# A change to a kernel

A Trainium2 kernel in raw Bass. Each change is traced through the code before it is run; then its result is given, and at the end why.

## The inputs

From the reference program:

~~~python
D_MODEL = 1024
BATCH = 1
SEQ = 512
DEPTH = 1
MIX_WIDTH = D_MODEL
POOL_WIDTH = D_MODEL // 4
POOL_WINDOWS = (2, 4, 8, 16)
POOL_GROUP = POOL_WIDTH // len(POOL_WINDOWS)
HEAD_DIM = 64
ATTN_WIDTH = MIX_WIDTH - POOL_WIDTH
N_HEADS = ATTN_WIDTH // HEAD_DIM
DILATED_CONFIGS = ((128, 1), (512, 4), (2048, 16))
BLOCK = 128
ROPE_THETA = 10000.0
IN_WIDTH = POOL_WIDTH + 3 * ATTN_WIDTH
_FF_RAW = -(-8 * D_MODEL // 3)
D_FF = ((_FF_RAW + 255) // 256) * 256
EPS = 1e-6
CHUNK = 64
Q_BLOCK = 128
H_DIFF = 4
H_FOX = 6
H_CHUNK = 6
N_PREV_CHUNKS = 8
REL_CLIP = 128
D_FF_2 = 2816
CONV_WIDTH = 3
PLE_DIM = 256
NEG_INF = -1e30
W_DIFF = H_DIFF * HEAD_DIM
W_FOX = H_FOX * HEAD_DIM
W_CHUNK = H_CHUNK * HEAD_DIM
MIX_WIDTH_2 = W_DIFF + W_FOX + W_CHUNK
IN_SIZES = (W_DIFF,) * 5 + (W_FOX,) * 3 + (H_FOX,) + (W_CHUNK,) * 3
IN_COLS = sum(IN_SIZES)
IN_SPLITS = tuple(int(c) for c in np.cumsum(IN_SIZES)[:-1])
_drawn_inputs = setup_inputs
def setup_inputs(seed=0):
    out = dict(first_inputs(seed))
    for name, value in second_inputs(seed + 1).items():
        if name != "x":
            out[name + "_2"] = value
    return out
def setup_inputs(seed=0):
    import zlib
    import numpy as np
    out = dict(_drawn_inputs(seed))
    spreads = {}
    factors = {'qk_gain_2': 3.888,
     'lam_params_2': 8.0,
     'subln_gain_2': 5.3,
     'rel_bias_2': 8.0,
     'conv_b_2': 6.306,
     'ln_ple_2': 38.568,
     'ln_ffn_2': 3.699}
    for name, (base, spread) in spreads.items():
        noise = np.random.default_rng([zlib.crc32(name.encode()), seed]).standard_normal(out[name].shape)
        drawn = base * np.exp(spread * noise) if base else spread * noise
        out[name] = __import__('jax').numpy.asarray(drawn.astype(out[name].dtype))
    for name, factor in factors.items():
        out[name] = (out[name] * factor).astype(out[name].dtype)
    return out
~~~

## The kernel

This version passes the check below. Parts that the changes do not touch are left out, as marked.

~~~python
from contextlib import ExitStack
import numpy as np
import concourse.bass as bass
from concourse import mybir
P = 128
S = 512
T = S // P
D = 1024
KB = D // P
FF = 2816
MT = FF // P
HD = 64
EPS = 1e-6
ROOT = 1.0 / 32
CW = 256
RB = 2
CHUNK = KB * CW
QUARTER = CHUNK // 4
KIB = 1024
HALF = 256
# ... lines 21 to 33 left out
KH = KB // 2
# ... lines 35 to 37 left out
POOL_PARTS = 4
OUT_ORDER = ((1, 2, 0, 3), (1, 2, 3, 0))
# ... lines 40 to 51 stand in the diff
    return 3 * p + (k + 1)
def norm_steps(b):
# ... lines 54 to 74 left out
    return sum(w for _, w in columns(chunk))
# ... lines 76 to 90 left out
        self.at, self.early = {}, early
# ... lines 92 to 94 left out
    def add(self, n, *steps):
        self.at.setdefault(n, []).extend(steps)
# ... lines 97 to 99 left out
    slots, first = Slots({k for k, chunk in enumerate(chunks) if chunk[0] == "d"}), {}
    n = loads = 0
    for k, chunk in enumerate(chunks):
        first[k] = n
# ... lines 104 to 112 left out
        for half in range(1 if chunk[0] == "pool" else 2):
# ... lines 114 to 156 left out
    at = -1
    for n, (m, t) in enumerate(units):
        at = max(at + 1, ready[m // 2])
# ... lines 160 to 223 left out
def two_blocks_kernel(nc, A, out):
# ... lines 225 to 229 left out
    N_OUT, N_DOWN, N_UP = D // (RB * P), MT // RB, 2 * (MT // 2)
    C_OUT1 = 2 * PAIRS + 1
    C_UP1 = C_OUT1 + N_OUT
    C_DOWN1 = C_UP1 + 4
# ... lines 234 to 240 stand in the diff
    G_OUT1 = n1.n["product"] - 2 * T
    G_UP1 = G_OUT1 + T * N_OUT
    G_DOWN1 = G_UP1 + 8
    G_MIX2 = G_DOWN1 + T * N_DOWN
# ... lines 245 to 251 stand in the diff
        pass
    mixers = []
    for b, (cnt, steps, chunks, units, c0, norm) in enumerate(((n1, steps1, chunks1, units1, 0, 0),
                                                               (n2, steps2, chunks2, units2, C_MIX2, 2))):
        m = Mixer()
        m.b, m.cnt, m.steps, m.chunks, m.c0, m.norm = b, cnt, steps, chunks, c0, norm
        m.c_out, m.st0 = ((C_OUT1, 0), (C_OUT2, N_OUT + N_DOWN))[b]
# ... lines 259 to 263 left out
        for k, chunk in enumerate(chunks):
            for half in range(1 if chunk[0] == "pool" else 2):
                m.load_at[k, half] = len(m.loads)
                m.loads.append((k, KH * half, KB if chunk[0] == "pool" else KH))
                last = ("poolproj", k, 1, POOL_PARTS - 1) if chunk[0] == "pool" else ("proj", k, half, T - 1)
# ... lines 269 to 298 left out
        m.bank, m.returned, given = {}, {}, []
# ... lines 300 to 317 left out
        first = (C_UP1, C_UP2)[b]
# ... lines 319 to 339 left out
        first = (9, 7, 4, 0)[t]
        return slice(first, first + t + 1)
    with ExitStack() as ctx:
        def sb(name, shape, dt=F32):
            return ctx.enter_context(nc.sbuf_tensor(name, shape, dt))
        def sem(name):
            return ctx.enter_context(nc.semaphore(name))
        x = sb("x", [P, T, D])
        h_hi = sb("h_hi", [P, KB, S], F32R)
        h_lo = sb("h_lo", [P, KB, S], F32R)
        w_raw = sb("w_raw", [P, 2, CHUNK])
        w_hi = sb("w_hi", [P, 2, CHUNK], F32R)
        w_lo = sb("w_lo", [P, 2, CHUNK], F32R)
# ... lines 353 to 377 left out
        ps = ctx.enter_context(nc.psum_tensor("ps", [P, 8, 512], F32))
        def at(name, kib, shape, dt=F32):
            assert kib * KIB + int(np.prod(shape[1:])) * 4 <= arena_kib * KIB, name
            return nc.alloc_sbuf_tensor_at(name, shape, dt, offset=arena_start + int(kib * KIB))
        hid = at("hid", 0, [P, MT, S])
# ... lines 383 to 387 left out
        act_gate = at("act_gate", 80, [P, 2, S])
        act_val = at("act_val", 84, [P, 2, S])
# ... lines 390 to 399 left out
        w_sum = [at(f"w_sum{i}", kib, [P, KH, P]) for i, kib in enumerate((56, 58, 104, 106))]
        p1, p35, p5 = (at(name, kib, [P, 2, HALF]) for name, kib in (("p1", 88), ("p35", 90), ("p5", 92)))
# ... lines 402 to 407 stand in the diff
        out_hi = [[at(f"out_hi{b}{j}", kib, [P, RB, S], F32R) for j, kib in enumerate(((24, 58), (24, 20))[b])] for b in range(2)]
        out_lo = [[at(f"out_lo{b}{j}", kib, [P, RB, S], F32R) for j, kib in enumerate(((66, 62), (28, 36))[b])] for b in range(2)]
# ... lines 410 to 442 left out
        lo_done = sem("lo_done")
        products_done = sem("products_done")
# ... lines 445 to 456 left out
        h_lo_done = sem("h_lo_done")
# ... lines 458 to 496 left out
        gate_silu = sem("gate_silu")
        gate_tap = sem("gate_tap")
        gate_conv = sem("gate_conv")
        val_tap = sem("val_tap")
        hid_done = sem("hid_done")
        tap_chain = sem("tap_chain")
        small_turned = sem("small_turned")
        pT_done = sem("pT_done")
        conv_cols_done = sem("conv_cols_done")
# ... lines 506 to 511 left out
        piece_lo = sem("piece_lo")
        part_done = sem("part_done")
# ... lines 514 to 519 stand in the diff
        N_CONST, N_HEADS = 11, 4
        def by_cols(slot):
            return [w[:, slot, :].rearrange("p (k n) -> p k n", k=KB) for w in (w_raw, w_hi, w_lo)]
# ... lines 523 to 534 left out
        TOK1, TOK2 = slice(0, HALF), slice(HALF, S)
# ... lines 536 to 541 left out
        def piece_source(name, e):
            return w_sum[int(name[1]) - 1][:, :, :] if name[0] == "S" else block_of(name, e)
        def tokens_of(h, half, tok):
            return h[:, KH * half:KH * half + KH, tok]
        def turned_sum(n):
# ... lines 547 to 552 stand in the diff
            return 8 * j + (16 - 8 * e)
        gate_row = ps[:, 7, :]
        late_gate = ps[:, 3, TOK2]
# ... lines 556 to 560 left out
        def hid_row(n, tok):
            return hid[:, bass.ds(n, 1), tok].rearrange("p o n -> p (o n)")
# ... lines 563 to 600 left out
        def _(sp):
            def load(c, slot, src, rows=False, first=False):
                if not first:
                    sp.wait_ge(lo_done, 4 * (c - 1))
                dst = (by_rows if rows else by_cols)(slot)[0]
                sp.dma_start(dst, src).then_inc(raw_in[slot], 16)
            def cols(w, col):
                return w.rearrange("(k p) n -> p k n", p=P)[:, :, bass.ds(col, CW)]
            def rows(w):
                return w.rearrange("(j k p) n -> j p k n", p=P, k=RB)
            def row_chunks(w, c0, slots_free=((), ())):
                n = w.shape[0] // (RB * P)
                odd = n % 2
                for sem_, value in slots_free[0]:
                    sp.wait_ge(sem_, value)
                if odd:
                    load(c0, c0 % 2, rows(w)[0], rows=True)
                for sem_, value in slots_free[1]:
                    sp.wait_ge(sem_, value)
                with sp.Fori(0, n // 2) as i:
                    for s in range(2):
                        load(2 * i + (c0 + odd + s), (c0 + odd + s) % 2, rows(w)[2 * i + (odd + s)], rows=True)
# ... lines 623 to 632 stand in the diff
                        load(C_UP1 + 2 * i + e, (C_UP1 + e) % 2, cols(w, CW * i))
                for e, w in enumerate((gate, up)):
                    sp.wait_ge(lo_done, 4 * (C_UP1 + e + 3))
                    sp.dma_start(by_cols((C_UP1 + e) % 2)[0], cols(w, 2 * CW)).then_inc(raw_block[e], 16)
                with sp.Fori(1, N_BLOCK // 2) as i:
                    for e, w in enumerate((gate, up)):
                        sp.wait_ge(piece_lo, round_done(2 * i + (e - 2)))
                        sp.wait_ge(w_sums, 8 * i + (4 * e - 4))
                        sp.dma_start(by_cols((C_UP1 + e) % 2)[0], cols(w, CW * i + 2 * CW)).then_inc(raw_block[e], 16)
            def load_projection(mx, n):
                c, (k, kb0, kbs) = mx.c0 + n, mx.loads[n]
                w = A["w_in_2" if mx.b else "w_in"][0].rearrange("(k p) n -> p k n", p=P)[:, kb0:kb0 + kbs, :]
                dst = projection_weights(mx, n)[0]
                if c >= 2:
                    sp.wait_ge(lo_done, 4 * (c - 1))
                at_ = 0
# ... lines 649 to 675 left out
            row_chunks(A["w_down"][0], C_DOWN1,
                       [[(piece_lo, round_done(N_BLOCK - 2 + e)), (w_sums, 4 * (N_BLOCK - 1 + e))] for e in range(2)])
# ... lines 678 to 685 stand in the diff
                (c, half), slot = divmod(j, 2), (C_GATE + j) % 2
                sp.wait_ge(lo_done, 4 * (C_GATE + j - 1))
                sp.dma_start(gate_weights(slot)[0], w[:, KH * half:KH * half + KH, 512 * c:512 * c + 512])\
                    .then_inc(raw_in[slot], 16)
            o = out[0].rearrange("(t p) n -> t p n", p=P)
            for i, (c, t, at_, wide) in enumerate(GATE_PIECES):
                col = slice(512 * c + at_, 512 * c + at_ + wide)
                sp.wait_ge(final_done, i + 1)
                sp.dma_start(o[t, :, col], x[:, t, col]).then_inc(out_in_dram, 16)
            sp.wait_ge(out_in_dram, 16 * len(GATE_PIECES))
        @block.gpsimd
        def _(pool):
            chain = [0]
            def link(ins):
                chain[0] += 1
                ins.then_inc(pool_chain, 1)
                pool.wait_ge(pool_chain, chain[0])
# ... lines 703 to 738 left out
            def mixer(mx):
                for s in mx.steps:
# ... lines 741 to 781 left out
                    elif kind in ("widen", "mean", "pool_d"):
                        m = s[1]
                        u, d, spare = pool_u[:, m, :], pool_d[:, m, :], (pool_d[:, 1, :], pool_u[:, 0, :])[m]
                        if kind == "widen":
                            j = s[2]
                            dst, src = (spare, d)[j % 2], (u, spare, d, spare)[j]
# ... lines 788 to 795 left out
                        elif kind == "mean":
# ... lines 797 to 799 left out
                            pool.wait_ge(lo_done, lo_split[0])
# ... lines 801 to 803 left out
                        else:
                            pool.tensor_tensor(d, d, u, ALU.subtract).then_inc(pool_out, 1)
            def first_weights():
# ... lines 807 to 812 stand in the diff
                def of_load(ins):
                    return ins.then_inc(w_sums, 1)
# ... lines 815 to 839 left out
            for g in range(4):
                low = HD * (g % 2)
# ... lines 842 to 871 left out
            pool.wait_ge(products_done, G_OUT2 + T)
            pool.dma_start(conv_rows[:, 0:3, :], A["conv_w_2"][0].rearrange("j (m q) -> m j q", q=P))\
                .then_inc(conv_in, 16)
            pool.dma_start(conv_rows[:, 3, :], A["conv_b_2"][0].rearrange("(m q) -> m q", q=P)).then_inc(conv_in, 16)
            pool.dma_start(p_tok[:, :, :], A["p_2"][0, 0].rearrange("(t p) n -> p t n", p=P)).then_inc(p_in, 16)
# ... lines 877 to 882 stand in the diff
            of_block = [0]
            def split_hi(c, slot, quarter, free):
                if quarter == 0:
                    act.wait_ge(raw_in[slot], raw_count(c) if isinstance(c, int) else
                                8 * c + (16 - 8 * slot + more_dmas(of_block[0], slot)))
                    if free is not None:
                        act.wait_ge(products_done, free)
                q = slice(QUARTER * quarter, QUARTER * quarter + QUARTER)
                act.activation(w_hi[:, slot, q], w_raw[:, slot, q], ACT.Copy).then_inc(hi_done, 1)
# ... lines 892 to 1045 left out
            def first_rows_hi():
                act.activation(st_hi[:, 0, :, :], hid[:, 0:RB, :], ACT.Copy).then_inc(st_hi_done, 1)
            def block_swiglu():
                def hi(name, e):
                    act.activation(piece(w_hi, name, e), piece_source(name, e), ACT.Copy).then_inc(piece_hi, 1)
                def turned_hi(n):
                    act.activation(turned_sum(n)[0], t_sums[n - 1][:, :, :], ACT.Copy).then_inc(t_hi_done, 1)
                def copy(dst, name, e):
                    act.activation(dst[:, e, :], acc(name, e), ACT.Copy).then_inc(part_copied, 1)
# ... lines 1055 to 1150 left out
                period(N_BLOCK - 2, 0, last=True)
                act.wait_ge(part_done, parts_done(N_BLOCK - 1, 3))
            def conv_swiglu(c0, g0, hid0):
# ... lines 1154 to 1185 stand in the diff
            act.dma_start(gain_row[:, :], bass.AP(A["ln_pre_mix"].tensor, A["ln_pre_mix"].offset, [[D, 1], [1, D]]))\
                .then_inc(gain_in[0], 16)
# ... lines 1188 to 1222 left out
        def _(dve):
            chain = [0]
            def link(ins):
                chain[0] += 1
                ins.then_inc(dve_chain, 1)
                dve.wait_ge(dve_chain, chain[0])
            def split_lo(c, slot, quarter):
                dve.wait_ge(hi_done, 4 * c + (quarter + 1))
                q = slice(QUARTER * quarter, QUARTER * quarter + QUARTER)
                dve.tensor_tensor(w_lo[:, slot, q], w_raw[:, slot, q], w_hi[:, slot, q].bitcast(F32), ALU.subtract).then_inc(lo_done, 1)
# ... lines 1233 to 1377 left out
                dve.tensor_tensor_reduce(out=prob[:, u % NPROB, 0:kn], in0=ps[:, mx.bank["S", m, t], 0:kn], in1=table, scale=-1.0,
                                         scalar=BIG, op0=ALU.add, op1=ALU.min, accum_out=neg_max[:, u % 8:u % 8 + 1])\
# ... lines 1380 to 1472 left out
            def first_rows_lo(st0):
                dve.wait_ge(st_hi_done, st0 + 1)
                dve.tensor_tensor(st_lo[:, 0, :, :], hid[:, 0:RB, :], st_hi[:, 0, :, :].bitcast(F32), ALU.subtract)\
                    .then_inc(st_lo_done, 1)
            def block_swiglu(st0):
                def lo(name, e, count):
                    dve.wait_ge(piece_hi, count)
                    dve.tensor_tensor(piece(w_lo, name, e), piece_source(name, e), piece(w_hi, name, e).bitcast(F32),
                                      ALU.subtract).then_inc(piece_lo, 1)
                def turned_lo(n):
                    hi, low = turned_sum(n)
                    dve.wait_ge(t_hi_done, n)
                    dve.tensor_tensor(low, t_sums[n - 1][:, :, :], hi.bitcast(F32), ALU.subtract).then_inc(t_lo_done, 1)
# ... lines 1486 to 1527 left out
                    dve.tensor_tensor(gate_row[:, TOK1], p1[:, 0, :], acc("C", 0), ALU.add).then_inc(sum_done, 1)
# ... lines 1529 to 1538 left out
                    dve.tensor_tensor(sums_to(p, e, 0, TOK2), acc("A", e), p35[:, e, :], ALU.add).then_inc(sum_done, 1)
# ... lines 1540 to 1558 left out
                    dve.tensor_tensor(sums_to(p + 1, 1 - e, 0, TOK1), p1[:, 1 - e, :], acc("C", 1 - e), ALU.add)\
# ... lines 1560 to 1575 left out
                    dve.tensor_tensor(sums_to(p, e, 1, TOK2), acc("A", e), p5[:, e, :], ALU.add).then_inc(sum_done, 1)
# ... lines 1577 to 1588 left out
                    dve.tensor_tensor(hid_row(p + 4, TOK1), acc("A", e), early_gate, ALU.mult)\
# ... lines 1590 to 1599 left out
                dve.tensor_tensor(hid_row(p + 3, TOK2), acc("A", 1), p35[:, 1, :], ALU.add).then_inc(sum_done, 1)
                gated(p)
                dve.wait_ge(part_done, parts_done(p, 2))
                dve.tensor_tensor(hid_row(p + 4, TOK2), acc("A", 1), p5[:, 1, :], ALU.add).then_inc(sum_done, 1)
                late_gated(p).then_inc(late_gate_read, 1)
                dve.wait_ge(part_done, parts_done(p, 3))
                dve.tensor_tensor(hid_row(p + 4, TOK1), acc("A", 1), early_gate, ALU.mult).then_inc(hid_done, 1)
            def conv_swiglu(c0, g0, st0):
                def taps(dst, m, src, col, ready, count, chain0, done):
                    dve.wait_ge(ready, count)
                    dve.scalar_tensor_tensor(out=dst[:, m, 1:S], in0=src[:, 0:S - 1],
                                             scalar=conv_cols[:, 1, bass.ds(col, 1)], in1=dst[:, m, 1:S],
                                             op0=ALU.mult, op1=ALU.add).then_inc(tap_chain, 1)
                    dve.wait_ge(tap_chain, chain0)
# ... lines 1614 to 1644 stand in the diff
                dve.tensor_tensor(w_lo[:, 0, q], w_raw[:, 0, q], w_hi[:, 0, q].bitcast(F32), ALU.subtract).then_inc(lo_done, 2)
            norm(0, False, 0, [first_weights])
            mixer(mixers[0])
            dve.wait_ge(shared_read, n1.n["shared"])
            dve.wait_ge(lo_done, 4 * (C_OUT1 + 2))
# ... lines 1650 to 1652 left out
            dve.wait_ge(hid_done, MT)
# ... lines 1654 to 1669 left out
            for j in range(GATE_LOADS):
                for t in range(T):
                    if j + 1 < GATE_LOADS:
                        split_lo(C_GATE + j + 1, (C_GATE + j + 1) % 2, t)
                    for i, at_, wide, _ in gate_pieces(j, t):
                        gate, col = sig[:, i % 2, 0:wide], slice(512 * (j // 2) + at_, 512 * (j // 2) + at_ + wide)
# ... lines 1676 to 1680 left out
        def _(pe):
            def products(out_, pairs, first=True, last=True):
                for n, (s_hi, s_lo, m_hi, m_lo) in enumerate(pairs):
                    pe.matmul(out_, s_hi, m_hi, start=first and n == 0, stop=False, skip_group_check=True)
                    pe.matmul(out_, s_hi, m_lo, start=False, stop=False, skip_group_check=True)
                    mm = pe.matmul(out_, s_lo, m_hi, start=False, stop=last and n == len(pairs) - 1,
                                   skip_group_check=True)
                return mm
# ... lines 1689 to 1704 left out
            def turned_projection(bank, m, slot):
                _, hi, lo = by_cols(slot)
                col = slice(P * m, P * m + P)
                return products(ps[:, bank, :], [(hi[:, k, col], lo[:, k, col], h_hi[:, k, :], h_lo[:, k, :])
                                                 for k in range(KB)])
# ... lines 1710 to 1909 left out
            def up_products(c0, b, gate_read, gate0, hid0, small_turns=None):
                def of_half(which, m, half):
                    _, hi, lo = by_cols((c0 + which) % 2)
                    tok, col = slice(256 * half, 256 * half + 256), slice(P * m, P * m + P)
                    for q in range(4):
                        if m == 0 and half == 0:
                            pe.wait_ge(lo_done, 4 * (c0 + which) + q + 1)
                        mm = products(ps[:, 2 * which + m, tok],
# ... lines 1918 to 1920 left out
                def pair(i):
                    for which in range(2):
                        pe.wait_ge(lo_done, 8 * i + 4 * (c0 + which + 1))
                        for m in range(2):
                            if which == 0:
                                pe.wait_ge(gate_read, 2 * i + (gate0 + m - 1))
                            else:
                                pe.wait_ge(hid_done, 2 * i + (hid0 + m - 1))
                            turned_projection(2 * which + m, m, (c0 + which) % 2).then_inc(products_done, 1)
                pe.wait_ge(h_lo_done, T * b + 2)
# ... lines 1931 to 1936 left out
                pe.wait_ge(h_lo_done, T * b + T)
                if small_turns:
                    small_turns()
# ... lines 1940 to 1949 stand in the diff
                hi, lo = piece(w_hi, name, e), piece(w_lo, name, e)
                products(bank, [(hi[:, k, :], lo[:, k, :], rows_hi[:, k, :], rows_lo[:, k, :]) for k in range(KH)],
                         first=first, last=True).then_inc(part_done, 1)
            def of_tokens(half, tok):
                return tokens_of(h_hi, half, tok), tokens_of(h_lo, half, tok)
# ... lines 1955 to 1978 left out
            def block_products():
# ... lines 1980 to 1987 left out
                over_periods(pe, block_period)
# ... lines 1989 to 1994 stand in the diff
            def last_p4():
                pe.wait_ge(sum_done, sums_read(N_BLOCK - 1, 2))
                part(acc("A", 1), "A22", 1, *turned_sum(4), False, round_done(N_BLOCK - 1, 7))
# ... lines 1998 to 2013 left out
            row_products(N_DOWN, C_DOWN1, N_OUT, 2, order=(2, 3, 1, 0),
                         bank_waits={2: [(gate_silu, MT)], 3: [(hid_done, MT - 1)], 1: [(late_gate_read, 1)],
                                     0: [(hid_done, MT)]}, between={3: last_p7, 1: last_p4})
# ... lines 2017 to 2025 stand in the diff
                turn_ahead(4, t)
                pe.wait_ge(h_lo_done, 4 * T + t + 1)
                row_tile(t, st_hi[:, 1], st_lo[:, 1], C_PP % 2, True, True).then_inc(products_done, 1)
            for j in range(GATE_LOADS):
                c, half = divmod(j, 2)
                _, hi, lo = gate_weights((C_GATE + j) % 2)
                for t in range(T):
                    if t == 0:
                        pe.wait_ge(lo_done, 4 * (C_GATE + j + 1))
                    if half == 0:
                        pe.wait_ge(pp_done, 2 * c + t // 2 + 1)
                    tok, pieces = slice(P * t, P * t + P), gate_pieces(2 * c + 1, t)
                    for i, at_, wide, _ in pieces:
# ... lines 2039 to 2041 left out
                        mm = products(gate_bank(c, t, at_, wide),
# ... lines 2043 to 2055 left out
    count = (seen & (dist <= 128)).astype(int) + (seen & (dist % 4 == 0)) + (seen & (dist % 16 == 0))
# ... lines 2057 to 2081 left out
    arrays, A = {}, {}
    for name, a in given.items():
        arrays[f"in_{name}_dram"] = a
        A[name] = nc.dram_tensor(f"in_{name}_dram", a.shape, mybir.dt.from_np(a.dtype), kind="ExternalInput").ap()
# ... lines 2086 to 2089 left out
~~~

## The check

Each version is built for the chip and then run in the instruction-level simulator with its race detector on. The run must end, and the outputs must be finite and agree with the reference within bounds. A version can fail by a data race, a semaphore race, a deadlock, NaN or inf, wrong values, a read of memory that it has not written, or a refusal by the build. The simulator fills memory that was never written with NaN and refuses most reads of bytes that still belong to an earlier tile.

## Change 1, to the kernel above

~~~diff
--- before.py
+++ after.py
@@ -40,12 +40,16 @@
 ATTENDED = ("qkv", "d", "fox", "chk")
 FIRST_TILES = ((0, 0), (0, 1), (1, 0), (1, 1), (0, 2), (0, 3), (1, 2), (1, 3))
 SEVEN = 7
+WHOLE = 3
+N_MIXED = MT // 2 - WHOLE
 LAST_TILES = ((0, 0), (0, 1), (1, 0), (1, 1), (0, 2), (0, 3), (1, 2), (1, 3))
 TILE_END = (-1, 0, 3, 4)
 def round_done(j, k=SEVEN):
     return SEVEN * j + (k - 2)
 def parts_done(p, k):
     return SEVEN * p + (k + 4)
+def gate_pieces_done(q, k):
+    return SEVEN * q + (k + 4)
 def copies_made(j, k):
     return 3 * j + k
 def sums_read(p, k):
@@ -234,7 +238,7 @@
     C_MIX2 = C_DOWN1 + N_DOWN
     C_OUT2 = C_MIX2 + 2 * len(chunks2)
     C_UP2 = C_OUT2 + N_OUT
-    C_DOWN2 = C_UP2 + N_UP
+    C_DOWN2 = C_UP2 + 2 * WHOLE
     C_PP = C_DOWN2 + N_DOWN
     C_GATE = C_PP + 1
     C_END = C_GATE + GATE_LOADS
@@ -245,7 +249,7 @@
     n2 = Counts(steps2, {**n1.n, "product": G_MIX2})
     G_OUT2 = n2.n["product"] - 2 * T
     G_UP2 = G_OUT2 + T * N_OUT
-    G_DOWN2 = G_UP2 + 2 * N_UP
+    G_DOWN2 = G_UP2 + 4 * WHOLE
     G_PP = G_DOWN2 + T * N_DOWN
     G_GATE = G_PP + T
     class Mixer:
@@ -402,6 +406,8 @@
         t_sums = [at(f"t_sum{i}", 20 + 4 * i, [P, KH, HALF]) for i in range(4)]
         t_hi = [at(f"t_hi{i}", kib, [P, KH, HALF], F32R) for i, kib in enumerate((60, 68, 76))]
         t_lo = [at(f"t_lo{i}", kib, [P, KH, HALF], F32R) for i, kib in enumerate((64, 72, 84))]
+        t3_lo = at("t3_lo", 88, [P, KH, HALF], F32R)
+        gate_p1, gate_p35, gate_p5 = (at(f"gate_p{n}", kib, [P, HALF]) for n, kib in ((1, 48), (35, 49), (5, 50)))
         mixT = at("mixT", 0, [P, KB, S])
         work = at("work", 16, [P, T, CW])
         vs = at("vs", 20, [P, 3, T, 2, P], F32R)
@@ -514,6 +520,21 @@
         sum_done = sem("sum_done")
         part_copied = sem("part_copied")
         late_gate_read = sem("late_gate_read")
+        raw_gate = sem("raw_gate")
+        raw_val = sem("raw_val")
+        gate_w_sums = sem("gate_w_sums")
+        gate_w_hi = sem("gate_w_hi")
+        gate_w_lo = sem("gate_w_lo")
+        val_w_hi = sem("val_w_hi")
+        val_w_lo = sem("val_w_lo")
+        gate_part = sem("gate_part")
+        val_part = sem("val_part")
+        gate_copied = sem("gate_copied")
+        gate_sum = sem("gate_sum")
+        gate_rest = sem("gate_rest")
+        t_sum2 = sem("t_sum2")
+        t_hi_done2 = sem("t_hi_done2")
+        t_lo_done2 = sem("t_lo_done2")
         t_sum = sem("t_sum")
         t_hi_done = sem("t_hi_done")
         t_lo_done = sem("t_lo_done")
@@ -547,6 +568,22 @@
             if n < 4:
                 return t_hi[n - 1][:, :, :], t_lo[n - 1][:, :, :]
             return tokens_of(h_hi, 0, TOK2), tokens_of(h_lo, 0, TOK2)
+        GATE_PLACE = {"S1": 0, "S2": 0, "S3": 0, "A11": 1, "A12": 2, "S4": 3, "A22": 3}
+        GATE_SLOT, VAL_SLOT = C_UP2 % 2, 1 - C_UP2 % 2
+        def gate_piece(w, name):
+            n = QUARTER * GATE_PLACE[name]
+            return w[:, GATE_SLOT, n:n + QUARTER].rearrange("p (k n) -> p k n", n=P)
+        def gate_block(name):
+            m, half = int(name[1]) - 1, int(name[2]) - 1
+            return by_cols(GATE_SLOT)[0][:, KH * half:KH * half + KH, P * m:P * m + P]
+        def gate_source(name):
+            return w_sum[int(name[1]) - 1][:, :, :] if name[0] == "S" else gate_block(name)
+        def gate_acc(name, e):
+            return ps[:, {"A": 4 + e, "B": 6, "C": 7}[name], TOK1]
+        def turned_sum2(n):
+            return (t_hi[2][:, :, :], t3_lo[:, :, :]) if n == 3 else turned_sum(n)
+        def val_quarter(q):
+            return slice(QUARTER * q, QUARTER * q + QUARTER)
         def acc(name, e):
             return ps[:, {"A": 4, "B": 5, "C": 6}[name] - 4 * e, 0:HALF]
         def raw_blocks(j, e):
@@ -623,10 +660,20 @@
             def out_chunks(w, c0, b):
                 for j, c in enumerate(OUT_ORDER[b]):
                     load(c0 + j, (c0 + j) % 2, rows(w)[c], rows=True)
-            def column_pairs(gate, up, off, c0):
-                with sp.Fori(0, N_UP // 2) as i:
-                    load(2 * i + c0, c0 % 2, cols(gate, CW * i))
-                    load(2 * i + (c0 + 1), (c0 + 1) % 2, cols(up, CW * i + off))
+            def mixed_pairs(w, c0):
+                for i in range(WHOLE):
+                    load(c0 + 2 * i, c0 % 2, cols(w, CW * i))
+                    load(c0 + 2 * i + 1, (c0 + 1) % 2, cols(w, CW * i + FF))
+                gate, val = by_cols(GATE_SLOT)[0], by_cols(VAL_SLOT)[0]
+                sp.wait_ge(lo_done, 4 * (c0 + 2 * WHOLE - 1))
+                sp.dma_start(gate, cols(w, CW * WHOLE)).then_inc(raw_gate, 16)
+                sp.wait_ge(lo_done, 4 * (c0 + 2 * WHOLE))
+                sp.dma_start(val, cols(w, CW * WHOLE + FF)).then_inc(raw_val, 16)
+                with sp.Fori(1, N_MIXED) as q:
+                    sp.wait_ge(gate_w_lo, gate_pieces_done(q - 1, 3))
+                    sp.dma_start(gate, cols(w, CW * q + CW * WHOLE)).then_inc(raw_gate, 16)
+                    sp.wait_ge(val_w_lo, 4 * q)
+                    sp.dma_start(val, cols(w, CW * q + (CW * WHOLE + FF))).then_inc(raw_val, 16)
             def blocks(gate, up):
                 for i in range(2):
                     for e, w in enumerate((gate, up)):
@@ -678,8 +725,8 @@
             for n in range(len(mixers[1].loads)):
                 load_projection(mixers[1], n)
             out_chunks(A["w_out_2"][0], C_OUT2, 1)
-            column_pairs(A["w_up_2"][0], A["w_up_2"][0], FF, C_UP2)
-            row_chunks(A["w_down_2"][0], C_DOWN2)
+            mixed_pairs(A["w_up_2"][0], C_UP2)
+            row_chunks(A["w_down_2"][0], C_DOWN2, [[(gate_w_lo, gate_pieces_done(N_MIXED - 1, 3))], [(val_w_lo, 4 * N_MIXED)]])
             load(C_PP, C_PP % 2, rows(A["w_ple_proj_2"][0])[0], rows=True)
             w = A["w_ple_gate_2"][0].rearrange("(k p) n -> p k n", p=P)
             for j in range(GATE_LOADS):
@@ -807,6 +854,35 @@
                 pool.wait_ge(lo_done, 2)
                 for piece in (2, 3):
                     weights_lo(mixers[0], 0, piece)
+            def token_sums():
+                t1, t2, t3, t4 = (t[:, :, :] for t in t_sums)
+                b11, b12, b21, b22 = ([tokens_of(h, half, tok).bitcast(F32) for h in (h_hi, h_lo)]
+                                      for half, tok in ((0, TOK1), (0, TOK2), (1, TOK1), (1, TOK2)))
+                for n, (t, more, less) in enumerate(((t1, b12, b11), (t2, b22, [t1]), (t3, b22, b12), (t4, b21, [t2]))):
+                    if n in (1, 3):
+                        pool.wait_ge(t_sum2, n)
+                    link(pool.tensor_tensor(t, more[0], less[0], ALU.subtract))
+                    ins = pool.tensor_tensor(t, t, more[1], ALU.add)
+                    if len(less) > 1:
+                        link(ins)
+                        ins = pool.tensor_tensor(t, t, less[1], ALU.subtract)
+                    ins.then_inc(t_sum2, 1)
+            def gate_sums(j, first=False):
+                s1, s2, s3, s4 = (s[:, :, :] for s in w_sum)
+                a11, a21, a12, a22 = (gate_block(name) for name in ("A11", "A21", "A12", "A22"))
+                pool.wait_ge(raw_gate, 16 * j + 16)
+                if not first:
+                    pool.wait_ge(gate_w_lo, SEVEN * j - 4)
+                pool.tensor_tensor(s1, a21, a22, ALU.add).then_inc(gate_w_sums, 1)
+                if not first:
+                    pool.wait_ge(gate_w_lo, SEVEN * j - 2)
+                pool.wait_ge(gate_w_sums, 4 * j + 1)
+                pool.tensor_tensor(s2, s1, a11, ALU.subtract).then_inc(gate_w_sums, 1)
+                pool.wait_ge(gate_w_sums, 4 * j + 2)
+                pool.tensor_tensor(s4, a12, s2, ALU.subtract).then_inc(gate_w_sums, 1)
+                if not first:
+                    pool.wait_ge(gate_w_lo, SEVEN * j)
+                pool.tensor_tensor(s3, a11, a21, ALU.subtract).then_inc(gate_w_sums, 1)
             def block_sums(j, e, first=False):
                 s1, s2, s3, s4 = (s[:, :, :] for s in w_sum)
                 a11, a21, a12, a22 = (block_of(name, e) for name in ("A11", "A21", "A12", "A22"))
@@ -877,6 +953,10 @@
             norm(3, False)
             pool.wait_ge(h_lo_done, 4 * T)
             gain(6, gain_pre[:, :], "ln_ple_2")
+            token_sums()
+            gate_sums(0, first=True)
+            with pool.Fori(1, N_MIXED) as q:
+                gate_sums(q)
             norm(4, False)
         @block.scalar
         def _(act):
@@ -1154,32 +1234,128 @@
                 def tap(dst, m, src, col, sem_):
                     act.activation(dst[:, m, :], src, ACT.Identity, bias=conv_cols[:, 3, bass.ds(col, 1)],
                                    scale=conv_cols[:, 2, bass.ds(col, 1)]).then_inc(sem_, 1)
-                def pair(i, first=False, last=False):
-                    if last:
-                        first_rows_hi()
-                    for q in range(0 if first else 4):
+                def silu(i, m):
+                    act.wait_ge(gate_conv, 2 * i + (m + 1))
+                    act.activation(act_gate[:, m, :], act_gate[:, m, :], ACT.Silu).then_inc(gate_silu, 1)
+                def hi(name):
+                    act.activation(gate_piece(w_hi, name), gate_source(name), ACT.Copy).then_inc(gate_w_hi, 1)
+                def val_hi(q):
+                    act.activation(w_hi[:, VAL_SLOT, val_quarter(q)], w_raw[:, VAL_SLOT, val_quarter(q)], ACT.Copy)\
+                        .then_inc(val_w_hi, 1)
+                def turned_hi(n):
+                    act.wait_ge(t_sum2, n)
+                    act.activation(turned_sum2(n)[0], t_sums[n - 1][:, :, :], ACT.Copy).then_inc(t_hi_done2, 1)
+                def copy(dst, name, e):
+                    act.activation(dst[:, :], gate_acc(name, e), ACT.Copy).then_inc(gate_copied, 1)
+                def whole_pair(i):
+                    for q in range(4 if i else 0):
                         split_hi(2 * i + (c0 + 1), (c0 + 1) % 2, q, 4 * i + g0)
-                    if first:
+                    if i == 0:
                         act.wait_ge(small_turned, 1)
                         act.activation(pT[:, :, :], ps[:, 4:6, :], ACT.Copy).then_inc(pT_done, 1)
                         act.wait_ge(conv_cols_done, 1)
                     for m in range(2):
                         act.wait_ge(products_done, 4 * i + (g0 + m + 1))
-                        if not first:
+                        if i:
                             act.wait_ge(hid_done, 2 * i + (hid0 + m - 1))
                         tap(act_gate, m, ps[:, m, :], 2 * i + m, gate_tap)
-                    for q in range(4):
-                        split_hi(2 * i + (c0 + 2), c0 % 2, q, 4 * i + (g0 + 2))
+                    if i < WHOLE - 1:
+                        for q in range(4):
+                            split_hi(2 * i + (c0 + 2), c0 % 2, q, 4 * i + (g0 + 2))
+                    else:
+                        act.wait_ge(raw_gate, 16)
+                        act.wait_ge(products_done, 4 * i + (g0 + 2))
+                        hi("A11")
+                        hi("A12")
+                        act.wait_ge(gate_w_sums, 1)
+                        hi("S1")
+                        act.wait_ge(gate_w_sums, 3)
+                        hi("S4")
                     for m in range(2):
-                        act.wait_ge(gate_conv, 2 * i + (m + 1))
-                        act.activation(act_gate[:, m, :], act_gate[:, m, :], ACT.Silu).then_inc(gate_silu, 1)
+                        silu(i, m)
+                    if i:
+                        turned_hi(2 * i - 1)
                     for m in range(2):
                         act.wait_ge(products_done, 4 * i + (g0 + m + 3))
                         tap(act_val, m, ps[:, 2 + m, :], 2 * i + (MT + m), val_tap)
-                pair(0, first=True)
-                with act.Fori(1, N_UP // 2 - 1) as i:
-                    pair(i)
-                pair(N_UP // 2 - 1, last=True)
+                    if i == 1:
+                        turned_hi(2)
+                def mixed_pair(q, e, first=False, last=False):
+                    i = q + WHOLE
+                    if last:
+                        first_rows_hi()
+                    if not first:
+                        act.wait_ge(gate_part, SEVEN * q)
+                        act.activation(ps[:, 1, TOK1], gate_acc("A", 1 - e), ACT.Copy).then_inc(gate_rest, 1)
+                        act.wait_ge(gate_w_sums, 4 * q + 3)
+                        hi("S4")
+                        for quarter in (2, 3):
+                            val_hi(quarter)
+                        second_tap(q - 1, i - 1)
+                    act.wait_ge(gate_part, SEVEN * q + 1)
+                    copy(gate_p5, "B", e)
+                    act.wait_ge(gate_w_sums, 4 * q + 2)
+                    hi("S2")
+                    act.wait_ge(gate_part, SEVEN * q + 2)
+                    copy(gate_p1, "A", e)
+                    if not first:
+                        silu(i - 1, 1)
+                    act.wait_ge(gate_part, SEVEN * q + 4)
+                    copy(gate_p35, "B", e)
+                    hi("A22")
+                    act.wait_ge(gate_part, SEVEN * q + 5)
+                    act.wait_ge(gate_w_sums, 4 * q + 4)
+                    hi("S3")
+                    if first:
+                        turned_hi(4)
+                    act.wait_ge(gate_sum, 3 * q + 2)
+                    act.wait_ge(hid_done, 2 * i + (hid0 - 1))
+                    tap(act_gate, 0, ps[:, 0, :], 2 * i, gate_tap)
+                    silu(i, 0)
+                    act.wait_ge(val_part, 2 * q + 1)
+                    tap(act_val, 0, ps[:, 2, :], 2 * i + MT, val_tap)
+                    if last:
+                        for quarter in range(3):
+                            split_hi_after(C_DOWN2, quarter, SEVEN * q + 6)
+                        split_hi_after(C_DOWN2, 3, SEVEN * q + 7)
+                    else:
+                        act.wait_ge(raw_gate, 16 * q + 32)
+                        hi("A11")
+                        hi("A12")
+                        act.wait_ge(gate_part, SEVEN * q + 6)
+                        act.wait_ge(gate_w_sums, 4 * q + 5)
+                        hi("S1")
+                    act.wait_ge(val_part, 2 * q + 2)
+                    tap(act_val, 1, ps[:, 3, :], 2 * i + (MT + 1), val_tap)
+                    if not last:
+                        act.wait_ge(raw_val, 16 * q + 32)
+                        for quarter in (0, 1):
+                            val_hi(quarter)
+                def split_hi_after(c, quarter, parts):
+                    act.wait_ge(gate_part, parts)
+                    split_hi(c, c % 2, quarter, None)
+                def second_tap(q, i):
+                    act.wait_ge(gate_sum, 3 * q + 3)
+                    act.wait_ge(gate_rest, q + 1)
+                    act.wait_ge(hid_done, 2 * i + hid0)
+                    tap(act_gate, 1, ps[:, 1, :], 2 * i + 1, gate_tap)
+                for i in range(WHOLE):
+                    whole_pair(i)
+                act.wait_ge(products_done, g0 + 4 * WHOLE)
+                act.wait_ge(raw_val, 16)
+                for quarter in range(4):
+                    val_hi(quarter)
+                mixed_pair(0, 0, first=True)
+                with act.Fori(1, N_MIXED // 2) as n:
+                    mixed_pair(2 * n - 1, 1)
+                    mixed_pair(2 * n, 0)
+                q = N_MIXED - 1
+                mixed_pair(q, 1, last=True)
+                act.wait_ge(gate_part, SEVEN * q + 7)
+                act.activation(ps[:, 1, TOK1], gate_acc("A", 1), ACT.Copy).then_inc(gate_rest, 1)
+                second_tap(q, q + WHOLE)
+                silu(q + WHOLE, 1)
+                act.wait_ge(val_part, 2 * N_MIXED)
             def first_weights():
                 for piece in range(2):
                     projection_hi(mixers[0], 0, piece)
@@ -1614,31 +1790,96 @@
                     return dve.scalar_tensor_tensor(out=dst[:, m, 2:S], in0=src[:, 0:S - 2],
                                                     scalar=conv_cols[:, 0, bass.ds(col, 1)], in1=dst[:, m, 2:S],
                                                     op0=ALU.mult, op1=ALU.add).then_inc(done, 1)
-                def pair(i, first=False, last=False):
-                    if last:
-                        first_rows_lo(st0)
-                    for q in range(0 if first else 4):
+                def gate_taps(i, m, chain0):
+                    taps(act_gate, m, ps[:, m, :], 2 * i + m, gate_tap, 2 * i + (m + 1), chain0, gate_conv)
+                def gated_value(i, m, chain0):
+                    taps(act_val, m, ps[:, 2 + m, :], 2 * i + (MT + m), val_tap, 2 * i + (m + 1), chain0, tap_chain)
+                    dve.wait_ge(tap_chain, chain0 + 1)
+                    dve.wait_ge(gate_silu, 2 * i + (MT + m + 1))
+                    dve.tensor_tensor(hid_row(2 * i + m, slice(0, S)), act_gate[:, m, :], act_val[:, m, :], ALU.mult)\
+                        .then_inc(hid_done, 1)
+                def lo(name, count):
+                    dve.wait_ge(gate_w_hi, count)
+                    dve.tensor_tensor(gate_piece(w_lo, name), gate_source(name), gate_piece(w_hi, name).bitcast(F32),
+                                      ALU.subtract).then_inc(gate_w_lo, 1)
+                def val_lo(j, quarter):
+                    dve.wait_ge(val_w_hi, 4 * j + (quarter + 1))
+                    at_ = val_quarter(quarter)
+                    dve.tensor_tensor(w_lo[:, VAL_SLOT, at_], w_raw[:, VAL_SLOT, at_], w_hi[:, VAL_SLOT, at_].bitcast(F32),
+                                      ALU.subtract).then_inc(val_w_lo, 1)
+                def turned_lo(n):
+                    hi, low = turned_sum2(n)
+                    dve.wait_ge(t_hi_done2, n)
+                    dve.tensor_tensor(low, t_sums[n - 1][:, :, :], hi.bitcast(F32), ALU.subtract).then_inc(t_lo_done2, 1)
+                def whole_pair(i):
+                    for q in range(4 if i else 0):
                         split_lo(2 * i + (c0 + 1), (c0 + 1) % 2, q)
-                    if first:
+                    if i == 0:
                         dve.wait_ge(small_turned, 2)
                         dve.tensor_copy(conv_cols[:, :, :], ps[:, 6, 0:8 * MT].rearrange("p (j m) -> p j m", j=4))\
                             .then_inc(conv_cols_done, 1)
                         dve.wait_ge(conv_cols_done, 1)
                     for m in range(2):
-                        taps(act_gate, m, ps[:, m, :], 2 * i + m, gate_tap, 2 * i + (m + 1), 6 * i + (m + 1), gate_conv)
-                    for q in range(4):
-                        split_lo(2 * i + (c0 + 2), c0 % 2, q)
+                        gate_taps(i, m, 6 * i + (m + 1))
+                    if i < WHOLE - 1:
+                        for q in range(4):
+                            split_lo(2 * i + (c0 + 2), c0 % 2, q)
+                    else:
+                        for n, name in enumerate(("A11", "A12", "S1", "S4")):
+                            lo(name, n + 1)
+                    if i:
+                        turned_lo(2 * i - 1)
                     for m in range(2):
-                        taps(act_val, m, ps[:, 2 + m, :], 2 * i + (MT + m), val_tap, 2 * i + (m + 1),
-                             6 * i + (2 * m + 3), tap_chain)
-                        dve.wait_ge(tap_chain, 6 * i + (2 * m + 4))
-                        dve.wait_ge(gate_silu, 2 * i + (MT + m + 1))
-                        dve.tensor_tensor(hid[:, bass.ds(2 * i + m, 1), :].rearrange("p o n -> p (o n)"),
-                                          act_gate[:, m, :], act_val[:, m, :], ALU.mult).then_inc(hid_done, 1)
-                pair(0, first=True)
-                with dve.Fori(1, N_UP // 2 - 1) as i:
-                    pair(i)
-                pair(N_UP // 2 - 1, last=True)
+                        gated_value(i, m, 6 * i + (2 * m + 3))
+                    if i == 1:
+                        turned_lo(2)
+                def add(dst, name, e, copied, part, copies, row_free):
+                    dve.wait_ge(gate_part, part)
+                    dve.wait_ge(gate_copied, copies)
+                    dve.wait_ge(gate_conv, row_free)
+                    dve.tensor_tensor(dst, copied[:, :], gate_acc(name, e), ALU.add).then_inc(gate_sum, 1)
+                def mixed_pair(q, e, first=False, last=False):
+                    i = q + WHOLE
+                    if last:
+                        first_rows_lo(st0)
+                    if not first:
+                        lo("S4", gate_pieces_done(q - 1, 7))
+                        for quarter in (2, 3):
+                            val_lo(q, quarter)
+                    lo("S2", gate_pieces_done(q, 1))
+                    if not first:
+                        gate_taps(i - 1, 1, 6 * i - 2)
+                    add(ps[:, 0, TOK1], "C", e, gate_p1, SEVEN * q + 3, 3 * q + 2, 2 * i - 1)
+                    if not first:
+                        gated_value(i - 1, 1, 6 * i - 1)
+                    lo("A22", gate_pieces_done(q, 2))
+                    add(ps[:, 0, TOK2], "A", e, gate_p35, SEVEN * q + 5, 3 * q + 3, 2 * i - 1)
+                    lo("S3", gate_pieces_done(q, 3))
+                    gate_taps(i, 0, 6 * i + 1)
+                    if first:
+                        turned_lo(4)
+                    gated_value(i, 0, 6 * i + 2)
+                    add(ps[:, 1, TOK2], "A", e, gate_p5, SEVEN * q + 6, 3 * q + 1, 2 * i)
+                    if last:
+                        for quarter in range(4):
+                            split_lo(C_DOWN2, C_DOWN2 % 2, quarter)
+                    else:
+                        for n, name in enumerate(("A11", "A12", "S1")):
+                            lo(name, gate_pieces_done(q, 4 + n))
+                        for quarter in (0, 1):
+                            val_lo(q + 1, quarter)
+                for i in range(WHOLE):
+                    whole_pair(i)
+                for quarter in range(4):
+                    val_lo(0, quarter)
+                mixed_pair(0, 0, first=True)
+                with dve.Fori(1, N_MIXED // 2) as n:
+                    mixed_pair(2 * n - 1, 1)
+                    mixed_pair(2 * n, 0)
+                mixed_pair(N_MIXED - 1, 1, last=True)
+                i = N_MIXED - 1 + WHOLE
+                gate_taps(i, 1, 6 * i + 4)
+                gated_value(i, 1, 6 * i + 5)
             def first_weights():
                 dve.wait_ge(hi_done, 2)
                 q = load_piece(mixers[0], 0, 0, 2)
@@ -1940,10 +2181,7 @@
                 for which in range(2):
                     for m in range(2):
                         of_half(which, m, 1).then_inc(products_done, 1)
-                if b == 1:
-                    pair(1)
-                    return
-                with pe.Fori(1, N_UP // 2) as i:
+                for i in range(1, 2 if b == 1 else WHOLE):
                     pair(i)
             def part(bank, name, e, rows_hi, rows_lo, first, count):
                 pe.wait_ge(piece_lo, count)
@@ -1989,6 +2227,53 @@
                 block_period(N_BLOCK - 2, 0)
                 pe.wait_ge(part_copied, copies_made(N_BLOCK - 1, 2))
                 part(acc("A", 1), "S2", 1, *turned_sum(2), False, round_done(N_BLOCK, 1))
+            def gate_part_of(name, e, bank, rows_hi, rows_lo, first, count):
+                pe.wait_ge(gate_w_lo, count)
+                hi, lo = gate_piece(w_hi, name), gate_piece(w_lo, name)
+                products(gate_acc(bank, e), [(hi[:, k, :], lo[:, k, :], rows_hi[:, k, :], rows_lo[:, k, :]) for k in range(KH)],
+                         first=first, last=True).then_inc(gate_part, 1)
+            def mixed_pair(q, e, first=False, last=False):
+                i = q + WHOLE
+                if first:
+                    pe.wait_ge(t_lo_done2, 1)
+                else:
+                    pe.wait_ge(gate_copied, 3 * q)
+                gate_part_of("S1", e, "B", *turned_sum2(1), True, SEVEN * q + 3)
+                if not first:
+                    pe.wait_ge(gate_rest, q)
+                gate_part_of("A11", e, "A", *of_tokens(0, TOK1), True, SEVEN * q + 3)
+                gate_part_of("A12", e, "C", *of_tokens(1, TOK1), True, SEVEN * q + 3)
+                pe.wait_ge(gate_copied, 3 * q + 1)
+                gate_part_of("S4", e, "B", *of_tokens(1, TOK2), False, SEVEN * q + 4)
+                if first:
+                    pe.wait_ge(t_lo_done2, 2)
+                pe.wait_ge(gate_copied, 3 * q + 2)
+                gate_part_of("S2", e, "A", *turned_sum2(2), False, gate_pieces_done(q, 1))
+                pe.wait_ge(val_w_lo, 4 * q + 4)
+                pe.wait_ge(hid_done, 2 * i + (MT - 1))
+                turned_projection(2, 0, VAL_SLOT).then_inc(val_part, 1)
+                pe.wait_ge(gate_sum, 3 * q + 2)
+                if first:
+                    pe.wait_ge(t_lo_done2, 3)
+                gate_part_of("S3", e, "A", *turned_sum2(3), False, gate_pieces_done(q, 3))
+                pe.wait_ge(hid_done, 2 * i + MT)
+                _, hi, lo = by_cols(VAL_SLOT)
+                for half in range(2):
+                    mm = products(ps[:, 3, :], [(hi[:, k, P:CW], lo[:, k, P:CW], h_hi[:, k, :], h_lo[:, k, :])
+                                                for k in range(KH * half, KH * half + KH)], first=half == 0, last=half == 1)
+                    if half:
+                        mm.then_inc(val_part, 1)
+                    if half == (0 if last else 1):
+                        pe.wait_ge(gate_sum, 3 * q + 3)
+                        if first:
+                            pe.wait_ge(t_lo_done2, 4)
+                        gate_part_of("A22", e, "A", *turned_sum2(4), False, gate_pieces_done(q, 2))
+            def mixed_products():
+                mixed_pair(0, 0, first=True)
+                with pe.Fori(1, N_MIXED // 2) as n:
+                    mixed_pair(2 * n - 1, 1)
+                    mixed_pair(2 * n, 0)
+                mixed_pair(N_MIXED - 1, 1, last=True)
             def last_p7():
                 pe.wait_ge(sum_done, sums_read(N_BLOCK - 1, 1))
                 part(acc("A", 1), "S3", 1, *turned_sum(3), False, round_done(N_BLOCK, 2))
@@ -2017,9 +2302,9 @@
             mixer(mixers[1])
             row_products(N_OUT, C_OUT2, N_OUT + N_DOWN, 3, start=2)
             up_products(C_UP2, 3, gate_conv, 0, MT, turn_small)
+            mixed_products()
             row_products(N_DOWN, C_DOWN2, 2 * N_OUT + N_DOWN, 4, order=(2, 3, 0, 1),
-                         bank_waits={2: [(pT_done, 1)], 3: [(conv_cols_done, 1)],
-                                     0: [(gate_conv, MT)], 1: [(hid_done, 2 * MT)]})
+                         bank_waits={2: [(gate_rest, N_MIXED)], 0: [(gate_conv, MT)], 1: [(hid_done, 2 * MT)]})
             pe.wait_ge(lo_done, 4 * (C_PP + 1))
             pe.wait_ge(st_lo_done, 2 * (N_OUT + N_DOWN) + 1)
             for t in range(T):
~~~

### Trace

1. Hunks, in order.
 - Constants: WHOLE = 3, N_MIXED = 22/2 - 3 = 8, `gate_pieces_done(q, k)` = 7q + k + 4.
 - C_DOWN2 = C_UP2 + 6, G_DOWN2 = G_UP2 + 12.
 - Arena: `t3_lo` at 88 KiB, `gate_p1/p35/p5` at 48, 49 and 50 KiB.
 - Fifteen new semaphores.
 - Helpers: gate pieces in four quarters of slot C_UP2 % 2, accumulators in banks 4/5, 6 and 7, and `turned_sum2`.
 - SP: `mixed_pairs`, and new `slots_free` for the second down projection.
 - Pool: `token_sums`, `gate_sums`.
 - ACT, DVE: `whole_pair` for i = 0..2, `mixed_pair` for q = 0..7.
 - PE: whole pairs, `mixed_products`, and new `bank_waits` for the last down projection.

2. Chunk counting. Chunks C_UP2 to C_UP2+5 are split, so `lo_done` reaches 4*C_DOWN2 when they end. The offset 6 keeps the parity that 22 had, so C_DOWN2 lands in the gate slot. `slots_free[0]` waits `gate_w_lo` 49+3+4 = 56. Pieces made: 4 at the start, 3 per q (24), A11/A12/S1 for q < 7 (21), S4 for q > 0 (7), which is 56. The value slot waits `val_w_lo` 32 = 4*8. Both are reachable and cover the raw reads.

3. Gate pieces. Cumulative order is A11, A12, S1, S4 (1 to 4), then S2 = 7q+5, A22 = 7q+6, S3 = 7q+7, next A11 = 7q+8, up to S4 = 7q+11. The PE order is S1, A11, A12, S4, S2, S3, A22 as `gate_part` 7q+1 to 7q+7. Can a quarter be overwritten early? S2 over S1 follows part 7q+1; A22 over S4 follows 7q+4; S3 over S2 follows 7q+5; next S1 follows 7q+6; next S4 follows `gate_part, SEVEN * q` of the next period. Each place is free when ACT writes it, and DVE's low part waits for the high part.

4. Accumulators, q = 0, e = 0. S1 starts bank 6, and `copy(gate_p5, "B", e)` follows part 1. S4 adds there after `gate_copied` 1. A11 starts bank 4, and S2 adds after `gate_copied` 2. DVE adds bank 7 to `gate_p1` for row 0, TOK1, then bank 4 to `gate_p35` for TOK2. S3 waits `gate_sum` 2 and A22 waits `gate_sum` 3. Only one group is open per bank, so no `first_mm` clears another's bits, the hazard the Trainium skill's PSUM page describes. Each new add takes one PSUM input. ACT's copy into bank 1 follows part 7, itself after `gate_sum` 3, so DVE's write to the same bank is finished.

5. Is there a cycle in period 0? PE passes S1, A11, A12, S4 and S2 on pieces and copies that ACT and DVE issue before anything later. The value product needs `val_w_lo` 4 and `hid_done` 2*3+21 = 27, the count after `gated_value(2, 0)`. DVE's `gated_value(3, 0)` needs `val_part` 1, which PE gives before waiting for `gate_sum` 3. In period 1, `second_tap(0, 3)` needs `gate_sum` 3, `gate_rest` 1 and `hid_done` 28, all from period 0 or earlier. For q = 7 the A22 product moves between the value halves and needs only `gate_sum` 24, issued before DVE's `split_lo(C_DOWN2, ...)`. No cycle shows.

6. Arena. Each `t_sum` is 4*256*4 = 4 KiB, so they span 20 to 36 KiB inside `hid`. Block 2 reaches row 10 (20 KiB) at i = 5, q = 2, while the last turned sum is read in q = 0. `t3_lo` at 88 to 92 avoids `act_val` at 84 to 88, which `t_lo[2]` would have hit.

7. Where does the fourth turned sum go? `turned_sum2(n)` diverts only n == 3, and for n = 4 falls into `turned_sum`, whose printed lines end `return tokens_of(h_hi, 0, TOK2), tokens_of(h_lo, 0, TOK2)`. That is h_hi and h_lo, k = 0..3, tokens 256 to 511: the normalised activations themselves. Does anything still need them? The four gate products of tokens do not: they use `of_tokens(0, TOK1)`, `of_tokens(1, TOK1)`, `of_tokens(1, TOK2)` and the turned sums. The value half, however, is an ordinary product: `turned_projection(2, 0, VAL_SLOT)` reads `h_hi[:, k, :], h_lo[:, k, :]` for every k and all 512 tokens, and the second value group reads the same.

8. Is the overwrite ordered against those reads? In `mixed_pair(0, 0, first=True)` ACT waits `gate_part` 5 and `gate_w_sums` 4, does `hi("S3")`, then `turned_hi(4)`, whose only wait is `t_sum2` 4. Nothing there waits on `val_part`. PE, after the S2 product that makes `gate_part` 5, waits `val_w_lo` 4 and `hid_done` 27 and starts `turned_projection(2, 0, VAL_SLOT)`, 24 matmuls reading that region. Neither side waits for the other. Both become free at about the same point: ACT has one piece copy in front, PE a long group. DVE's `turned_lo(4)` waits `t_hi_done2` 4 and comes after `gate_taps(i, 0, ...)`, again with no `val_part` wait.

9. Could an indirect wait order it? ACT's later `act.wait_ge(val_part, 2 * q + 1)` stands after `turned_hi(4)`, so it does not help. The reverse order is no better: PE's `t_lo_done2` 4 wait stands before A22, after both value groups of period 0. The second value group waits `hid_done` 2*3+22 = 28, from `gated_value(2, 1)` in the whole pairs, and `gate_sum` 2 before S3; DVE issues both before `turned_lo(4)`. Hence both value groups of q = 0 are unordered with the writes.

10. Consequence beyond the race. For q = 1..7 the value products read T4 in place of the k = 0..3, TOK2 activations. The hid rows 8 to 21 are then wrong for tokens 256 to 511 on any schedule. That wrong result surfaces only at the output comparison, later than the race in period 0.

11. Remaining places. `token_sums` reads b12 for t1 and t3 only before `t_sum2` 3, so `turned_hi(4)` after count 4 does not race with Pool. The last down projection: tile 2 waits `gate_rest` 8, which covers banks 4/5 if tiles use bank pairs; the lines of `row_products` are left out. Banks 6 and 7 are covered through `gate_sum` 24. The final `val_part` 16 wait on ACT protects the value slot from the next split.

12. Weighing. The fault met first is ACT's write of `turned_sum2(4)[0]` into h_hi against PE's value products of period 0, which no semaphore orders. The wrong values are certain too, but would be seen only at the end. With the race detector on, the forecast is a data race.

Verdict before the run: it fails with a data race (chance of passing: 3 in 100).

### Result

The version failed with a data race.

~~~text
RaceCondition: Single-core race (core 0)
WRITE(h_hi) without proper synchronization with prior op READ(h_hi) which is PE instruction #5921, but this WRITE is only synchronized with PE instructions through #5918.
Prior Instruction I-12693 :  PE Matmult out=[dt.float32@ps_set+1024:[[4096, 128], [1, 512]]] in=[dt.float32r@h_hi_set:[[4096, 128], [1, 512]], dt.float32r@w_lo_set+2048:[[4096, 128], [1, 128]]] start_tensor_calc=False stop_tensor_calc=False tile_size=(128, 128) tile_position=(0, 0) 
Current Instruction I-3441 : ACT Activation wait:S[t_sum2]>=4 out=[dt.float32r@h_hi_set+256:[[4096, 128], [512, 4], [1, 256]]] in=[dt.float32@t_sum3_77_set:[[1024, 128], [1, 1024]], 0, 1, 0] func=ActivationFunctionType.Copy  update:S[t_hi_done2]++1
~~~

## Trying a fix

Step 8 found it: ACT's `turned_hi(4)` writes h_hi+256, ordered only through PE #5918, while value matmul #5921 reads h_hi with the slot 1 weights at w_lo+2048. Step 10 rules out a mere wait, so T4 needs storage outside h; `st_hi[:, 0]` and `st_lo[:, 0]` supply it.

~~~diff
--- before.py
+++ after.py
@@ -582,4 +582,7 @@
             return ps[:, {"A": 4 + e, "B": 6, "C": 7}[name], TOK1]
         def turned_sum2(n):
+            if n == 4:
+                return tuple(st[:, 0, :, :].rearrange("p r s -> p (r s)").rearrange("p (k n) -> p k n", n=HALF)
+                             for st in (st_hi, st_lo))
             return (t_hi[2][:, :, :], t3_lo[:, :, :]) if n == 3 else turned_sum(n)
         def val_quarter(q):
@@ -1283,6 +1286,4 @@
                 def mixed_pair(q, e, first=False, last=False):
                     i = q + WHOLE
-                    if last:
-                        first_rows_hi()
                     if not first:
                         act.wait_ge(gate_part, SEVEN * q)
@@ -1357,4 +1358,5 @@
                 silu(q + WHOLE, 1)
                 act.wait_ge(val_part, 2 * N_MIXED)
+                first_rows_hi()
             def first_weights():
                 for piece in range(2):
@@ -1841,6 +1843,4 @@
                 def mixed_pair(q, e, first=False, last=False):
                     i = q + WHOLE
-                    if last:
-                        first_rows_lo(st0)
                     if not first:
                         lo("S4", gate_pieces_done(q - 1, 7))
@@ -1881,4 +1881,5 @@
                 gate_taps(i, 1, 6 * i + 4)
                 gated_value(i, 1, 6 * i + 5)
+                first_rows_lo(st0)
             def first_weights():
                 dve.wait_ge(hi_done, 2)
~~~

The value products keep h intact, and each `st` half holds 2*512 = 4*256 values. `first_rows_hi` now follows `val_part` 16, which PE raises after the last A22, and `first_rows_lo` follows `st_hi_done`; no count changes. That slot was already written beside the live tensors of q = 7, so an overlap is unlikely. The left-out placement of `st_hi` and a second fault behind the race remain the risks. A pass is likely. Chance of passing: 77 in 100.

The patched version passed the check.

The run confirms that the race is gone and that the outputs agree; the patched version was not run on a chip. It cures the fault: h_hi and h_lo keep the activations for all eight periods. It gives up the split of the first down-projection rows during the last `mixed_pair`, now made after it. That `st_hi[:, 0]` and `st_lo[:, 0]` are free from q = 0 was inferred, since the left-out lines place them.

## Why change 1 failed

The deciding rule comes from code and message together: a write over data that another engine still reads needs a wait that covers every such read, and `gate_part` 5 covers only PE's work through the S2 product. Parking a sum in an operand also needs that operand's old values to have no later reader.

Before the change both held: the first feed-forward's `block_products` makes its products from blocks and sums, its printed parts show no plain value projection, and the old second one used no turned sums.

A chip is harmed. The Trainium skill's page on the architecture says that engines are ordered only by semaphores. Even if period 0 won the race, periods 1 to 7 would multiply T4 for the value half (not run).

The trace in hindsight. Steps 7 and 8 decided it. Four slips. Step 5 says the waits of `second_tap(0, 3)` are all met from period 0 or earlier; `gate_rest` 1 comes from ACT's own copy at the start of `mixed_pair` for q = 1, in period 1, but it is issued before `second_tap`, so there is still no cycle. Step 7 speaks of "The four gate products of tokens"; three use `of_tokens` (A11, A12, S4), and the other four take turned sums. Step 8 says "24 matmuls reading that region"; the group has 8 * 3 = 24, but only k = 0..3 touch it, which is 12. Step 5 says that the A22 product of q = 7 "needs only `gate_sum` 24"; `gate_part_of` also makes it wait for `gate_w_lo` 55, which DVE issues earlier, so that adds no cycle.

The counts 56, 32, 27, 28 and 24 recompute correctly. Step 11's bank cover for the down projection rests on the left-out lines of `row_products`. The failing run shows the h_hi race only. The h_lo race of `turned_lo(4)` and step 10's wrong rows 8 to 21 follow from the code and no run showed them; the patched version has neither.

To carry over. When a scheme of block sums is applied to only one of two matrices sharing an operand, check every helper that parks an intermediate in that operand. The other matrix's plain products may still read it, in the same period or in later ones.
